# A change to a kernel

A Trainium2 kernel in Tile for eight cores. Each change is traced through the code before it is run; then its result is given, and at the end why.

## The inputs

From the reference program:

~~~python
D_MODEL = 2048
BATCH = 1
SEQ = 512
DEPTH = 1
HEAD_DIM = 64
N_HEADS_A = 16
N_HEADS_B = 16
N_KV_B = 2
REP_B = N_HEADS_B // N_KV_B
D_A = N_HEADS_A * HEAD_DIM
D_B = N_HEADS_B * HEAD_DIM
D_KV_B = N_KV_B * HEAD_DIM
D_MIX = D_A + D_B
IN_COLS = 3 * D_A + D_B + 2 * D_KV_B
N_ALIBI = N_HEADS_A + N_HEADS_B
DILATED_CFG = ((128, 1), (512, 4), (2048, 16))
SWA_WINDOW = 128
BLK = 128
D_FF = -(-(8 * D_MODEL) // (3 * 256)) * 256
EPS = 1e-6
kernel_name = "hybrid_dilated_swa_sink_alibi"
_drawn_inputs = setup_float32
def setup_float32(seed: int = 0) -> dict:
    key = jax.random.key(0)
    ks = jax.random.split(key, 12)
    f32 = jnp.float32
    x = jax.random.normal(ks[0], (BATCH, SEQ, D_MODEL), f32)
    attn_norm = 1.0 + 0.05 * jax.random.normal(ks[1], (DEPTH, D_MODEL), f32)
    w_in = jax.random.normal(ks[2], (DEPTH, D_MODEL, IN_COLS), f32) * D_MODEL ** -0.5
    sinks = 0.5 * jax.random.normal(ks[3], (DEPTH, N_HEADS_B), f32)
    out_norm_a = 1.0 + 0.05 * jax.random.normal(ks[4], (DEPTH, D_A), f32)
    out_norm_b = 1.0 + 0.05 * jax.random.normal(ks[5], (DEPTH, D_B), f32)
    w_out = jax.random.normal(ks[6], (DEPTH, D_MIX, D_MODEL), f32) * D_MIX ** -0.5
    ffn_norm = 1.0 + 0.05 * jax.random.normal(ks[7], (DEPTH, D_MODEL), f32)
    w_gate = jax.random.normal(ks[8], (DEPTH, D_MODEL, D_FF), f32) * D_MODEL ** -0.5
    w_up = jax.random.normal(ks[9], (DEPTH, D_MODEL, D_FF), f32) * D_MODEL ** -0.5
    w_down = jax.random.normal(ks[10], (DEPTH, D_FF, D_MODEL), f32) * D_FF ** -0.5
    final_norm = 1.0 + 0.05 * jax.random.normal(ks[11], (D_MODEL,), f32)
    return {"x": x, "attn_norm": attn_norm, "w_in": w_in, "sinks": sinks,
            "out_norm_a": out_norm_a, "out_norm_b": out_norm_b, "w_out": w_out,
            "ffn_norm": ffn_norm, "w_gate": w_gate, "w_up": w_up, "w_down": w_down,
            "final_norm": final_norm}
def setup_float32(seed=0):
    import zlib
    import numpy as np
    out = dict(_drawn_inputs(seed))
    spreads = {}
    factors = {}
    for name, (base, spread) in spreads.items():
        noise = np.random.default_rng([zlib.crc32(name.encode()), seed]).standard_normal(out[name].shape)
        drawn = base * np.exp(spread * noise) if base else spread * noise
        out[name] = __import__('jax').numpy.asarray(drawn.astype(out[name].dtype))
    for name, factor in factors.items():
        out[name] = (out[name] * factor).astype(out[name].dtype)
    return out
def setup_inputs():
    return {k: jnp.asarray(v).astype(jnp.bfloat16) for k, v in setup_float32(0).items()}
~~~

## The kernel

This version passes the check below.

~~~python
import contextlib
import numpy as np
from concourse import mybir
import concourse.bass as bass
from concourse.masks import make_identity
ALL = ("core_a", "core_b", "hbm")
BF = mybir.dt.bfloat16
F32 = mybir.dt.float32
F32R = mybir.dt.float32r
ACT = mybir.ActivationFunctionType
ALU = mybir.AluOpType
AX = mybir.AxisListType
ET = mybir.EngineType
EPS = 1e-6
NEG = -1e30
D = 2048
def input_shard_spec():
    return {
        "sinks": (None, ALL),
        "out_norm_a": (None, ALL),
        "out_norm_b": (None, ALL),
        "w_out": (None, None, ALL),
        "ffn_norm": (None, ALL),
        "w_gate": (None, None, ALL),
        "w_up": (None, None, ALL),
        "w_down": (None, None, ALL),
        "final_norm": (ALL,),
    }
def tables():
    p = np.arange(128)[:, None]
    j = np.arange(512)[None, :]
    dist = 384 + p - j
    mult = ((dist <= 128).astype(np.float64) + (dist % 4 == 0) + (dist % 16 == 0)) * (dist >= 0)
    lnm = np.where(mult > 0, np.log(np.maximum(mult, 1e-9)), NEG).astype(np.float32)
    idx = np.arange(32, dtype=np.float64)
    s = np.exp2(-8.0 * (idx + 1.0) / 32)
    sa, sb = s[0::2], s[1::2]
    sl = np.stack([[-sa[2 * c], -sa[2 * c + 1], -sb[2 * c], -sb[2 * c + 1]] for c in range(8)])
    return lnm, np.broadcast_to(sl[:, None, :], (8, 128, 4)).astype(np.float32).copy()
def weave(dense, light):
    n, m = len(dense), len(light)
    i = 0
    for j, f in enumerate(light):
        f()
        upto = (j + 1) * n // m
        while i < upto:
            dense[i]()
            i += 1
    while i < n:
        dense[i]()
        i += 1
def kernel(tc, ins, outs):
    nc = tc.nc
    G = [list(range(8))]
    x = ins["x"][0]
    w_in = ins["w_in"][0]
    out = outs[0][0]
    lnm_np, sl_np = tables()
    lnm_d = nc.inline_tensor(lnm_np, name="lnm")
    sl_d = nc.inline_tensor(sl_np, name="slopes")
    def after(later, earlier):
        tc.add_manual_dep(later.ins, earlier.ins.name,
                          mybir.DependencyInfo(mybir.DependencyClass.Sync, mybir.DependencyReason.DATA), reason="order")
    with contextlib.ExitStack() as st:
        st.enter_context(tc.manual_schedule(engines={ET.PE, ET.DVE, ET.Activation, ET.Pool, ET.SP}))
        pool = st.enter_context(tc.sbuf_pool(name="sb", bufs=1))
        rot = st.enter_context(tc.sbuf_pool(name="rot", bufs=3))
        attn_cm = tc.sbuf_pool(name="attn", bufs=1, side="right")
        attn = attn_cm.__enter__()
        psum = st.enter_context(tc.psum_pool(name="ps", bufs=1))
        upl = st.enter_context(tc.sbuf_pool(name="upl", bufs=2))
        early_cm = tc.sbuf_pool(name="early", bufs=1)
        early = early_cm.__enter__()
        nbufs = {"mm": 3, "S": 2, "PT": 2, "po": 1}
        def bank(tag, shape, dt=F32):
            return psum.tile(shape, dt, tag=tag, name=tag, bufs=nbufs[tag])
        GX = pool.tile([128, 4, 8, 260], BF, name="GX")
        G2 = pool.tile([128, 4, 8, 258], BF, name="G2")
        AC = pool.tile([128, 2, 5, 8, 256], BF, name="AC")
        AR = pool.tile([128, 2, 4, 256], BF, name="AR")
        wd = pool.tile([128, 6, 8, 256], BF, name="wd")
        wdf = wd[:].rearrange("p j r f -> p (j r f)")
        acf = AC[:].rearrange("p h j r f -> p (h j r f)")
        xT = wdf[:, 0:8192].rearrange("p (k s) -> p k s", k=16)
        xs = [wdf[:, 8192:10240], wdf[:, 10240:12288], acf[:, 0:2048], acf[:, 2048:4096]]
        wkv = acf[:, 4096:8192].rearrange("p (k c) -> p k c", k=16)
        g2f = G2[:].rearrange("p t r f -> p (t r f)")
        gxf = GX[:].rearrange("p i r f -> p (i r f)")
        cc = st.enter_context(
            tc.collective(replica_groups=G, shared_outs=[t[:] for t in (GX, G2, AC, AR)], sems=26)
        )
        sems = list(cc.sems)
        def bcast(dst, src, pattern, sizes=None):
            sem = sems.pop(0)
            inc = cc.remote_dma_broadcast_einops(dst.bitcast(F32), src.bitcast(F32), remote_sem=sem, repeat=pattern,
                                                 sizes=sizes)
            trig = cc.last_trigger
            cc.wait_inc(sem, inc, acquire=[dst])
            return trig
        xv = x.rearrange("(t p) d -> p t d", p=128)
        wA = [g2f[:, 4128 + 2048 * i:4128 + 2048 * i + 2048].rearrange("p (k c) -> p k c", k=16) for i in range(2)]
        wA.append(acf[:, 16896:18944].rearrange("p (k c) -> p k c", k=16))
        wA.append(acf[:, 10240:12288].rearrange("p (k c) -> p k c", k=16))
        wv = w_in.rearrange("(k p) c -> p k c", p=128)
        gains = early.tile([16, 128], BF, name="gains")
        gain2 = early.tile([4, 128], BF, name="gain2")
        aux = AR[:].rearrange("p h b f -> p (h b f)").bitcast(F32)
        lnm, dist = aux[:, 0:512], aux[:, 512:1024]
        slc = pool.tile([128, 4], F32, name="slc")
        snk = pool.tile([128, 2], BF, name="snk")
        def ld_x(t):
            nc.sync.dma_start(out=xs[t], in_=xv[:, t, :])
        def ld_wa(kc):
            for i in range(3):
                nc.sync.dma_start(out=wA[i][:, 4 * kc:4 * kc + 4, :],
                                  in_=wv[:, 4 * kc:4 * kc + 4, bass.ds(pid * 128 + 1024 * i, 128)])
        nc.scalar.dma_start(out=gains[0:16, :], in_=ins["attn_norm"][0].rearrange("(k p) -> k p", p=128))
        nc.scalar.dma_start(out=gain2[0:1, :], in_=ins["out_norm_a"][:, :])
        nc.scalar.dma_start(out=gain2[1:2, :], in_=ins["out_norm_b"][:, :])
        nc.scalar.dma_start(out=gain2[2:4, :], in_=ins["ffn_norm"][0].rearrange("(k p) -> k p", p=128))
        ld_x(0)
        ld_x(1)
        pid = nc.sync.partition_id()
        ld_wa(0)
        ld_x(2)
        ld_x(3)
        ld_wa(1)
        nc.sync.dma_start(out=slc[:], in_=sl_d[bass.ds(pid, 1), :, :].rearrange("o p f -> (o p) f"))
        nc.sync.dma_start(out=snk[:], in_=ins["sinks"][:, :].to_broadcast([128, 2]))
        ld_wa(2)
        ld_wa(3)
        nc.sync.dma_start(out=lnm[:, 256:512], in_=lnm_d[:, 256:512])
        for kc in range(2):
            nc.sync.dma_start(out=wkv[:, 8 * kc:8 * kc + 8, :], in_=wv[:, 8 * kc:8 * kc + 8, 4096:4352])
        for kc in range(2):
            nc.sync.dma_start(out=wA[3][:, 8 * kc:8 * kc + 8, :],
                              in_=wv[:, 8 * kc:8 * kc + 8, bass.ds(pid * 128 + 3072, 128)])
        nc.sync.dma_start(out=lnm[:, 0:256], in_=lnm_d[:, 0:256])
        wo = pool.tile([128, 16, 256], BF, name="wo")
        xo = pool.tile([128, 4, 256], BF, name="xo")
        gf = pool.tile([128, 256], BF, name="gf")
        def ld_wo(q, gate=None):
            d = nc.sync.dma_start(out=wo[:, 8 * q:8 * q + 8, :],
                                  in_=ins["w_out"][0].rearrange("(k p) c -> p k c", p=128)[:, 8 * q:8 * q + 8, :])
            if gate is not None:
                after(d, gate)
        ld_wo(0)
        wgu = {}
        def ld_up(n, b, gate, p=pool, qs=(0, 1)):
            lo = min(256 * b, 448)
            if (n, b) not in wgu:
                wgu[n, b] = p.tile([128, 16, 256], BF, name=f"{n}{b}", bufs=1)
            for q in qs:
                d = nc.sync.dma_start(out=wgu[n, b][:, 8 * q:8 * q + 8, :],
                                      in_=ins[n][0].rearrange("(k p) c -> p k c", p=128)[:, 8 * q:8 * q + 8, lo:lo + 256])
                after(d, gate)
        warm = pool.tile([128, 512], BF, name="warm")
        nc.vector.memset(warm[:], 0.5)
        idb = pool.tile([128, 128], BF, name="idb")
        make_identity(nc, idb[:])
        idf = pool.tile([128, 128], F32, name="idf")
        make_identity(nc, idf[:])
        onf = pool.tile([128, 128], F32, name="onf")
        nc.vector.memset(onf[:], 1.0)
        onr = pool.tile([128, 128], F32R, name="onr")
        nc.vector.tensor_copy(out=onr[:], in_=onf[:])
        onb = pool.tile([128, 1], BF, name="onb")
        nc.vector.memset(onb[:], 1.0)
        mhalf = pool.tile([128, 4], F32, name="mhalf")
        nc.vector.memset(mhalf[:], -0.5)
        gc = pool.tile([128, 4], F32, name="gc")
        gcb = pool.tile([128, 16], BF, name="gcb")
        gcf = pool.tile([128, 16], F32, name="gcf")
        mhs = pool.tile([128, 1], F32, name="mhs")
        epst = pool.tile([128, 1], F32, name="epst")
        nc.vector.memset(epst[:], EPS)
        def rstd_from(dst, src, n):
            w = int(np.prod(dst.shape[1:]))
            nc.gpsimd.tensor_scalar(out=dst, in0=src, scalar1=1.0 / n, scalar2=EPS, op0=ALU.mult, op1=ALU.add)
            nc.gpsimd.tensor_tensor(out=dst, in0=dst, in1=mhalf[:, 0:w], op=ALU.pow)
        def diag(rstd, n):
            dg = rot.tile([128, n, 128], F32R, name="dg", bufs=2)
            for t in range(n):
                nc.vector.tensor_scalar(out=dg[:, t, :], in0=idf[:], scalar1=rstd[:, t:t + 1], scalar2=None,
                                        op0=ALU.mult)
            return dg
        def bc_diag(dst, dg, n):
            ps = bank("S", [128, 128 * n])
            for t in range(n):
                nc.tensor.matmul(ps[:, t * 128:(t + 1) * 128], onr[:], dg[:, t, :], start=True, stop=True)
            nc.scalar.copy(out=dst, in_=ps[:])
        def bc_rows(dst, rstd, n):
            bc_diag(dst, diag(rstd, n), n)
        nc.gpsimd.iota(dist, pattern=[[-1, 512]], base=384, channel_multiplier=1,
                       allow_small_or_imprecise_dtypes=True)
        mA = [attn.tile([128, 512], F32, name=f"mA{h}") for h in range(2)]
        mB = [attn.tile([128, 256], F32, name=f"mB{h}") for h in range(2)]
        nsk = pool.tile([128, 2], F32, name="nsk")
        LB0 = [attn.tile([128, 129], F32, name=f"LBz{h}") for h in range(2)]
        LB = [[attn.tile([128, 257], F32, name=f"LB{h}{i}") for i in range(2)] for h in range(2)]
        def biases():
            nc.vector.tensor_scalar(out=nsk[:], in0=snk[:], scalar1=-1.0, scalar2=None, op0=ALU.mult)
            for h in range(2):
                nc.vector.tensor_copy(out=LB0[h][:, 128:129], in_=nsk[:, h:h + 1])
                for i in range(2):
                    nc.vector.tensor_copy(out=LB[h][i][:, 256:257], in_=nsk[:, h:h + 1])
                nc.vector.tensor_scalar(out=mB[h][:], in0=dist[:, 256:512], scalar1=slc[:, 2 + h:3 + h], scalar2=None,
                                        op0=ALU.mult)
                nc.gpsimd.affine_select(out=mB[h][:], in_=mB[h][:], compare_op=ALU.is_ge, fill=NEG, base=128,
                                        pattern=[[-1, 256]], channel_multiplier=1)
                nc.gpsimd.affine_select(out=mB[h][:], in_=mB[h][:], compare_op=ALU.is_ge, fill=NEG, base=-1,
                                        pattern=[[1, 256]], channel_multiplier=-1)
        def bias_a(c):
            cs = slice(256 * c, 256 * c + 256)
            for h in range(2):
                nc.vector.scalar_tensor_tensor(out=mA[h][:, cs], in0=dist[:, cs], scalar=slc[:, h:h + 1],
                                               in1=lnm[:, cs], op0=ALU.mult, op1=ALU.add)
        ssq = pool.tile([128, 4, 4], F32, name="ssq")
        rstd1 = pool.tile([128, 4], F32, name="rstd1")
        r1bc = attn.tile([128, 512], F32, name="r1bc")
        qT, kT, vA = [attn.tile([128, 512], BF, name=n) for n in ("qTa", "kTa", "vA")]
        qTb, kTb = [attn.tile([128, 512], BF, name=n) for n in ("qTb", "kTb")]
        vB = attn.tile([128, 256], BF, name="vB")
        acc = {}
        def x_tr(t, kh, act=False, tag="PT"):
            def f():
                tp = bank(tag, [128, 8, 128], BF)
                for k in range(8):
                    nc.tensor.transpose(tp[:, k, :], xs[t][:, (8 * kh + k) * 128:(8 * kh + k + 1) * 128], idb[:])
                if act:
                    for k in range(8):
                        nc.scalar.mul(xT[:, 8 * kh + k, t * 128:(t + 1) * 128], tp[:, k, :],
                                      gcf[:, 8 * kh + k:8 * kh + k + 1])
                    return
                nc.vector.tensor_tensor(out=xT[:, 8 * kh:8 * kh + 8, t * 128:(t + 1) * 128], in0=tp[:],
                                        in1=gcb[:, 8 * kh:8 * kh + 8].unsqueeze(2).to_broadcast([128, 8, 128]),
                                        op=ALU.mult)
            return f
        def x_sq(t, q, n):
            w = D // n
            junk = acf[:, 14848:16896]
            nc.scalar.activation(out=junk[:, 0:w], in_=xs[t][:, q * w:(q + 1) * w], func=ACT.Square,
                                 accum_out=ssq[:, t, q:q + 1])
        def x_rstd(hf, n):
            ts = slice(2 * hf, 2 * hf + 2)
            if n == 1:
                rstd_from(rstd1[:, ts], ssq[:, ts, 0], D)
            else:
                nc.vector.reduce_sum(out=rstd1[:, ts], in_=ssq[:, ts, 0:n], axis=AX.X)
                rstd_from(rstd1[:, ts], rstd1[:, ts], D)
        def qk_a(kc, hf, part=None):
            k0, k1 = {None: (0, 4), 0: (0, 2), 1: (2, 4)}[part]
            def f():
                if kc == 0 and k0 == 0:
                    acc["qk", hf] = bank("mm", [128, 2, 256])
                qk = acc["qk", hf]
                for k in range(4 * kc + k0, 4 * kc + k1):
                    r = xT[:, k, 256 * hf:256 * hf + 256]
                    nc.tensor.matmul(qk[:, 0, :], wA[0][:, k, :], r, start=k == 0, stop=k == 15, skip_group_check=True)
                    nc.tensor.matmul(qk[:, 1, :], wA[1][:, k, :], r, start=False, stop=k == 15, skip_group_check=True)
            return f
        def ev_qk(hf):
            qk = acc["qk", hf]
            hs = slice(256 * hf, 256 * hf + 256)
            nc.vector.scalar_tensor_tensor(out=qT[:, hs], in0=qk[:, 0, :], scalar=0.125, in1=r1bc[:, hs],
                                           op0=ALU.mult, op1=ALU.mult)
            nc.vector.tensor_tensor(out=kT[:, hs], in0=qk[:, 1, :], in1=r1bc[:, hs], op=ALU.mult)
        def v_a(kc, hf, part=None):
            k0, k1 = {None: (0, 4), 0: (0, 2), 1: (2, 4)}[part]
            def f():
                if kc == 0 and k0 == 0:
                    acc["v", hf] = bank("mm", [128, 2, 128])
                v = acc["v", hf]
                for k in range(4 * kc + k0, 4 * kc + k1):
                    for t in range(2):
                        nc.tensor.matmul(v[:, t, :], xT[:, k, 256 * hf + t * 128:256 * hf + (t + 1) * 128],
                                         wA[2][:, k, :], start=(k == 0 and t == 0), stop=k == 15,
                                         skip_group_check=True)
            return f
        def ev_v(hf):
            for t in range(2):
                nc.scalar.mul(vA[:, 256 * hf + t * 128:256 * hf + (t + 1) * 128], acc["v", hf][:, t, :],
                              rstd1[:, 2 * hf + t:2 * hf + t + 1])
        wg = acf[:, 12288:14336].rearrange("p (k i c) -> p k i c", k=16, i=2)
        xg = acf[:, 8192:10240].rearrange("p (k c) -> p k c", k=16)
        KVR = acf[:, 18944:20480].rearrange("p (r f) -> p r f", r=8)
        rg = pool.tile([128, 1], F32, name="rg")
        kk = early.tile([128, 2, 64], BF, name="kk")
        kvs = early.tile([128, 192], BF, name="kvs")
        def kv_prep(kc):
            ks = slice(8 * kc, 8 * kc + 8)
            for i in range(2):
                nc.gpsimd.tensor_copy(out=wg[:, ks, i, :], in_=wkv[:, ks, bass.ds(grp * 64 + 128 * i, 64)])
        def kv_x():
            nc.gpsimd.tensor_copy(out=xg, in_=xT[:, :, bass.ds(tok * 128, 128)])
        def kv_mm(k0):
            def f():
                if k0 == 0:
                    acc["kv"] = bank("mm", [128, 128])
                for k in range(k0, k0 + 8):
                    nc.tensor.matmul(acc["kv"][:], xg[:, k, :], wg[:, k, :, :].rearrange("p a b -> p (a b)"),
                                     start=k == 0, stop=k == 15)
            return f
        def kv_ev():
            p = acc["kv"]
            nc.vector.tensor_scalar(out=kk[:], in0=p[:, 0:64].unsqueeze(1).to_broadcast([128, 2, 64]),
                                    scalar1=rg[:], scalar2=None, op0=ALU.mult)
            nc.scalar.mul(kvs[:, 128:192], p[:, 64:128], rg[:])
        def kv_send():
            tp = bank("PT", [128, 128], BF)
            nc.tensor.transpose(tp[:], kk[:].rearrange("p a b -> p (a b)"), idb[:])
            nc.vector.tensor_copy(out=kvs[:, 0:128], in_=tp[:])
            bcast(KVR, kvs[:], "R p f -> S p R f")
        def kv_recv():
            nc.gpsimd.tensor_copy(out=kTb[:].rearrange("p (t f) -> p t f", t=4), in_=KVR[:, bass.ds(grp * 4, 4), 0:128])
            nc.gpsimd.tensor_copy(out=vB[:].rearrange("p (t f) -> p t f", t=4), in_=KVR[:, bass.ds(grp * 4, 4), 128:192])
        def q_b(c, hf):
            def f():
                hs = slice(256 * hf, 256 * hf + 256)
                if c == 0:
                    acc["qb"] = bank("mm", [128, 256])
                for k in range(4 * c, 4 * c + 4):
                    nc.tensor.matmul(acc["qb"][:], wA[3][:, k, :], xT[:, k, hs], start=k == 0, stop=k == 15)
                if c == 3:
                    nc.vector.scalar_tensor_tensor(out=qTb[:, hs], in0=acc["qb"][:], scalar=0.125, in1=r1bc[:, hs],
                                                   op0=ALU.mult, op1=ALU.mult)
            return f
        trig = {}
        def attention(is_a, hf):
            q, k, v = (qT, kT, vA) if is_a else (qTb, kTb, vB)
            go, gcol = (0, 0) if is_a else (2, 1)
            st8 = {}
            def s1(t):
                def f():
                    k0 = 0 if is_a else max(0, t - 1)
                    nb = t + 1 - k0
                    nk = nb * 128
                    nm = rot.tile([128, 2], F32, name="nm", bufs=4)
                    ss = rot.tile([128, 2], F32, name="ss", bufs=4)
                    sps, Ls, Ps = [], [], []
                    for h in range(2):
                        hp = slice(64 * h, 64 * h + 64)
                        sp = bank("S", [128, 512])
                        nc.tensor.matmul(sp[:, 0:nk], q[hp, t * 128:(t + 1) * 128], k[hp, k0 * 128:k0 * 128 + nk],
                                         start=True, stop=True)
                        sps.append(sp)
                    for h in range(2):
                        if is_a:
                            L = attn.tile([128, 512], F32, name="L", bufs=3)
                            bias, init, ne = mA[h][:, 512 - nk:512], 3e38, nk
                        else:
                            L = LB0[h] if t == 0 else LB[h][t % 2]
                            bias, init, ne = mB[h][:, 256 - nk:256], nsk[:, h:h + 1], nk + 1
                        nc.vector.tensor_tensor_reduce(out=L[:, 0:nk], in0=sps[h][:, 0:nk], in1=bias, scale=-1.0,
                                                       scalar=init, op0=ALU.add, op1=ALU.min,
                                                       accum_out=nm[:, h:h + 1])
                        P = attn.tile([128, 513], BF, name="P", bufs=4)
                        nc.scalar.activation(out=P[:, 0:ne], in_=L[:, 0:ne], func=ACT.Exp, bias=nm[:, h:h + 1],
                                             scale=-1.0, accum_out=ss[:, h:h + 1])
                        Ps.append(P)
                    st8[t] = (k0, nb, nk, Ps, ss)
                return f
            def s1b(t):
                def f():
                    k0, nb, nk, Ps, ss = st8[t]
                    nc.vector.reciprocal(out=ss[:], in_=ss[:])
                    Pns = []
                    for h in range(2):
                        Pn = attn.tile([128, 512], BF, name="Pn", bufs=4)
                        nc.vector.tensor_scalar(out=Pn[:, 0:nk], in0=Ps[h][:, 0:nk], scalar1=ss[:, h:h + 1],
                                                scalar2=None, op0=ALU.mult)
                        Pns.append(Pn)
                    st8[t] = (k0, nb, nk, Pns)
                return f
            def s2(t):
                def f():
                    k0, nb, nk, Ps = st8[t]
                    pt = bank("PT", [128, 2, nk], BF)
                    for h in range(2):
                        for b in range(nb):
                            nc.tensor.transpose(pt[:, h, b * 128:(b + 1) * 128], Ps[h][:, b * 128:(b + 1) * 128], idb[:])
                    pts = attn.tile([128, 2, 512], BF, name="pts", bufs=2)
                    (nc.scalar.copy if t == 3 and is_a else nc.vector.tensor_copy)(out=pts[:, :, 0:nk], in_=pt[:])
                    st8[t] = (k0, nb, pts)
                return f
            def s3(t):
                def f():
                    k0, nb, pts = st8[t]
                    if t % 2 == 0:
                        st8["sq"] = attn.tile([128, 256], BF, name="sq", bufs=2)
                        st8["sd"] = attn.tile([128, 2, 130], BF, name="sd", bufs=4)
                    sq, sd = st8["sq"], st8["sd"]
                    po = bank("po", [128, 128])
                    for h in range(2):
                        hp = slice(64 * h, 64 * h + 64)
                        for b in range(nb):
                            kb = k0 + b
                            vv = (v[:, kb * 128 + 64 * h:kb * 128 + 64 * h + 64] if is_a
                                  else v[:, kb * 64:kb * 64 + 64])
                            nc.tensor.matmul(po[hp, :], vv, pts[:, h, b * 128:(b + 1) * 128], start=b == 0,
                                             stop=b == nb - 1)
                    i = t % 2
                    nc.scalar.activation(out=sq[:, 128 * i:128 * i + 128], in_=po[:], func=ACT.Square)
                    nc.scalar.mul(sd[:, i, 0:128], po[:], gc[:, gcol:gcol + 1])
                return f
            def s4():
                sq, sd = st8["sq"], st8["sd"]
                pq = bank("po", [128, 2])
                for i in range(2):
                    nc.tensor.matmul(pq[:, i:i + 1], sq[:, 128 * i:128 * i + 128], onb[:], start=True, stop=True)
                trig[is_a, hf] = nc.scalar.copy(out=sd[:, :, 128:130].bitcast(F32).rearrange("p t o -> p (t o)"),
                                                in_=pq[:])
                gw = GX[:, go + hf, :, :]
                bcast(gw, sd[:].rearrange("p t f -> p (t f)"), "R p f -> S p R f")
            return {"s1": s1, "s1b": s1b, "s2": s2, "s3": s3, "s4": s4}
        x1 = pool.tile([128, 4, 256], F32, name="x1")
        rab = pool.tile([128, 2, 4], F32, name="rab")
        def w_out(hf):
            st8 = {}
            def part(t, i):
                def f():
                    if i == 1:
                        st8[1, t] = bank("mm", [128, 256])
                    elif t % 2 == 0:
                        st8[0] = bank("mm", [128, 2, 256])
                    dst = st8[1, t][:] if i == 1 else st8[0][:, t % 2, :]
                    for r in range(8):
                        o = 130 * (t % 2)
                        nc.tensor.matmul(dst, GX[:, 2 * i + hf, r, o:o + 128], wo[:, 8 * i + r, :], start=r == 0,
                                         stop=r == 7)
                return f
            def stats(i):
                def f():
                    for t in (2 * hf, 2 * hf + 1):
                        o = 130 * (t % 2) + 128
                        nc.vector.reduce_sum(out=rab[:, i, t:t + 1],
                                             in_=GX[:, 2 * i + hf, :, o:o + 2].bitcast(F32).rearrange("p r o -> p (r o)"), axis=AX.X)
                    ts = slice(2 * hf, 2 * hf + 2)
                    rstd_from(rab[:, i, ts], rab[:, i, ts], 1024)
                return f
            def fin_a(t):
                def f():
                    nc.vector.scalar_tensor_tensor(out=x1[:, t, :], in0=st8[0][:, t % 2, :], scalar=rab[:, 0, t:t + 1],
                                                   in1=xo[:, t, :], op0=ALU.mult, op1=ALU.add)
                return f
            def finx(t):
                def f():
                    x1b = rot.tile([128, 256], BF, name="x1b", bufs=2)
                    nc.vector.scalar_tensor_tensor(out=x1b[:], in0=st8[1, t][:], scalar=rab[:, 1, t:t + 1],
                                                   in1=x1[:, t, :], op0=ALU.mult, op1=ALU.add)
                    st8["x", t] = x1b
                return f
            def fint(t):
                def f():
                    x1b = st8["x", t]
                    s2 = rot.tile([128, 258], BF, name="s2", bufs=4)
                    junk = rot.tile([128, 256], BF, name="junk", bufs=2)
                    nc.scalar.activation(out=junk[:, 0:256], in_=x1b[:], func=ACT.Square,
                                         accum_out=s2[:, 256:258].bitcast(F32))
                    tp = bank("S" if t == 1 else "PT", [128, 256], BF)
                    for c in range(2):
                        nc.tensor.transpose(tp[:, c * 128:(c + 1) * 128], x1b[:, c * 128:(c + 1) * 128], idb[:])
                    for c in range(2):
                        if hf == 0:
                            g = nc.scalar.mul(s2[:, c * 128:(c + 1) * 128], tp[:, c * 128:(c + 1) * 128], gc[:, 2 + c:3 + c])
                        else:
                            g = nc.vector.tensor_scalar(out=s2[:, c * 128:(c + 1) * 128], in0=tp[:, c * 128:(c + 1) * 128],
                                                    scalar1=gc[:, 2 + c:3 + c], scalar2=None, op0=ALU.mult)
                    trig["x1", t] = g
                    bcast(G2[:, t, :, :], s2[:], "R p f -> S p R f")
                return f
            def finr(t):
                nc.vector.scalar_tensor_tensor(out=x1[:, t, :], in0=st8[1, t][:], scalar=rab[:, 1, t:t + 1],
                                               in1=x1[:, t, :], op0=ALU.mult, op1=ALU.add)
            a, b = 2 * hf, 2 * hf + 1
            return {"A": [part(a, 0), part(b, 0)], "SA": stats(0), "FA": [fin_a(a), fin_a(b)], "SB": stats(1),
                    "B": [part(a, 1), part(b, 1)], "X": [finx(a), finx(b)], "T": [fint(a), fint(b)],
                    "R": lambda: (finr(a), finr(b))}
        rstd2 = pool.tile([128, 4], F32, name="rstd2")
        r2bc = pool.tile([128, 2, 256], F32, name="r2bc")
        def up_stats(hf):
            for t in (2 * hf, 2 * hf + 1):
                nc.vector.reduce_sum(out=rstd2[:, t:t + 1],
                                     in_=G2[:, t, :, 256:258].bitcast(F32).rearrange("p r o -> p (r o)"), axis=AX.X)
            ts = slice(2 * hf, 2 * hf + 2)
            rstd_from(rstd2[:, ts], rstd2[:, ts], D)
            box = []
            return (lambda: box.append(diag(rstd2[:, ts], 2))), (lambda: bc_diag(r2bc[:, hf, :], box[0], 2))
        def up(j, hf):
            st8 = {}
            def rhs(k):
                return G2[:, 2 * hf:2 * hf + 2, k // 2, (k % 2) * 128:(k % 2) * 128 + 128]
            def mm(i, k0):
                def f():
                    if i == 0 and k0 == 0:
                        st8["p"] = bank("mm", [128, 2, 256] if j < 5 else [128, 1, 256])
                    lo = 64 if j == 4 else (j % 2) * 128
                    w = wgu["wr"] if j == 5 else wgu[("w_gate", "w_up")[i], j // 2]
                    for k in range(k0, k0 + 8):
                        lw = w[:, k, :] if j == 5 else w[:, k, lo:lo + 128]
                        nc.tensor.matmul(st8["p"][:, i, :].rearrange("p (t f) -> p t f", t=2), lw, rhs(k),
                                         start=k == 0, stop=k == 15)
                return f
            def mt(i, t):
                def f():
                    if t == 0 and i == 0:
                        st8["p"] = bank("mm", [128, 2, 256])
                    for k in range(16):
                        nc.tensor.matmul(st8["p"][:, i, t * 128:t * 128 + 128], wgu[("w_gate", "w_up")[i], 0][:, k, 0:128],
                                         G2[:, t, k // 2, (k % 2) * 128:(k % 2) * 128 + 128], start=k == 0,
                                         stop=k == 15)
                return f
            def fin():
                p = st8["p"]
                n = 128 if j < 5 else 64
                sl = upl.tile([128, 256], BF, name="sl")
                ac = upl.tile([128, 256], BF, name="ac", bufs=3)
                if j < 5:
                    gs = upl.tile([128, 2, 256], F32, name="gs")
                    nc.vector.tensor_tensor(out=gs[:], in0=p[:],
                                            in1=r2bc[:, hf:hf + 1, :].to_broadcast([128, 2, 256]), op=ALU.mult)
                    g, u = gs[:, 0, :], gs[:, 1, :]
                else:
                    gs = upl.tile([128, 2, 256], F32, name="gs")
                    nc.vector.tensor_tensor(out=gs[0:64, 0, :], in0=p[0:64, 0, :], in1=r2bc[0:64, hf, :], op=ALU.mult)
                    nc.vector.tensor_tensor(out=gs[0:64, 1, :], in0=p[64:128, 0, :], in1=r2bc[64:128, hf, :],
                                            op=ALU.mult)
                    g, u = gs[0:64, 0, :], gs[0:64, 1, :]
                nc.scalar.activation(out=sl[0:n], in_=g, func=ACT.Silu)
                nc.vector.tensor_tensor(out=ac[0:n], in0=sl[0:n], in1=u, op=ALU.mult)
                if j < 5:
                    bcast(AC[:, hf, j, :, :], ac[:], "R p f -> S p R f")
                else:
                    bcast(AR[:, hf, :, :], ac[0:64], "R (a b) f -> S (R a) b f", {"a": 16, "b": 4})
            ps = [mm(0, 0), mm(0, 8)] + ([mm(1, 0), mm(1, 8)] if j < 5 else [])
            if (j, hf) == (0, 0):
                ps = [mt(0, 0), mt(1, 0), mt(0, 1), mt(1, 1)]
            return ps + [fin]
        rf = pool.tile([128, 4], F32, name="rf")
        def down(t, hs=(0,)):
            ts = slice((t % 2) * 128, (t % 2) * 128 + 128)
            for h in hs:
                c0, w = ((0, 192), (192, 64))[h] if t == 3 else (0, 256)
                cs = slice(c0, c0 + w)
                pd = bank("mm", [128, w])
                for j in range(5):
                    for r in range(8):
                        nc.tensor.matmul(pd[:], AC[:, t // 2, j, r, ts], wd[:, j, r, cs], start=(j == 0 and r == 0),
                                         stop=False)
                for b in range(4):
                    nc.tensor.matmul(pd[:], AR[:, t // 2, b, ts], wd[:, 5, b, cs], start=False, stop=b == 3)
                x2 = lp.tile([128, w], F32, name=f"x2{w}")
                s3 = lp.tile([128, w + 2], BF, name=f"s3{w}")
                ds, ss = (slice(2, w + 2), slice(0, 2)) if w == 192 else (slice(0, w), slice(w, w + 2))
                nc.vector.tensor_tensor(out=x2[:], in0=pd[:], in1=x1[:, t, cs], op=ALU.add)
                junk = rot.tile([128, 256], BF, name="junk", bufs=2)
                trig["sq", t] = nc.scalar.activation(out=junk[:, 0:w], in_=x2[:], func=ACT.Square,
                                                     accum_out=s3[:, ss].bitcast(F32))
                nc.vector.tensor_tensor(out=s3[:, ds], in0=x2[:], in1=gf[:, cs], op=ALU.mult)
                xr = gxf[:, 2064 * t:2064 * t + (2080 if t == 3 else 2064)].rearrange("p (r f) -> p r f", r=8)
                dst = xr if t < 3 else xr[:, :, 0:194] if h == 0 else xr[:, :, 194:260]
                bcast(dst, s3[:], "R p f -> S p R f")
        def finish(t):
            r = rf[:, t:t + 1]
            if t < 3:
                xr = gxf[:, 2064 * t:2064 * t + 2064].rearrange("p (r f) -> p r f", r=8)
                nc.vector.reduce_sum(out=r, in_=xr[:, :, 256:258].bitcast(F32).rearrange("p r o -> p (r o)"), axis=AX.X)
            else:
                xr = gxf[:, 6192:8272].rearrange("p (r f) -> p r f", r=8)
                xf = gxf[:, 6192:8272].bitcast(F32).rearrange("p (r f) -> p r f", r=8)
                nc.vector.reduce_sum(out=r, in_=xf[:, :, 0:130:129], axis=AX.XY)
            nc.scalar.activation(out=r, in_=r, func=ACT.Sqrt, scale=1.0 / D, bias=epst[:])
            nc.vector.reciprocal(out=r, in_=r)
        def finish_out(t):
            r = rf[:, t:t + 1]
            w = 258 if t < 3 else 260
            xr = gxf[:, 2064 * t:2064 * t + 8 * w].rearrange("p (r f) -> p r f", r=8)
            d = 0 if t < 3 else 2
            n = 1 if t < 3 else 4
            for g in range(n):
                ot = lp.tile([128, 8 // n, 256], BF, name=f"ot{n}", bufs=max(2, n))
                nc.vector.tensor_scalar(out=ot[:], in0=xr[:, 8 // n * g:8 // n * g + 8 // n, d:d + 256], scalar1=r,
                                        scalar2=None, op0=ALU.mult)
                last = nc.sync.dma_start(out=out[t * 128:(t + 1) * 128, 2048 // n * g:2048 // n * g + 2048 // n],
                                         in_=ot[:].rearrange("p r c -> p (r c)"))
            return last
        def dummy(n):
            def f():
                ps = bank("po", [128, 512])
                for _ in range(n):
                    nc.tensor.matmul(ps[:], warm[:, 0:128], warm[:], start=True, stop=True)
            return f
        ppid = nc.gpsimd.partition_id()
        grp = ppid // 4
        tok = ppid % 4
        dummy(6)()
        gps = bank("S", [128, 16], BF)
        nc.tensor.transpose(gps[:], gains[:], idb[0:16, 0:16])
        nc.vector.tensor_copy(out=gcb[:], in_=gps[:])
        nc.vector.tensor_copy(out=gcf[:], in_=gps[:])
        x_tr(0, 0)()
        x_tr(0, 1, True, "S")()
        x_tr(1, 0)()
        x_tr(1, 1, False, "S")()
        x_sq(0, 0, 1)
        x_sq(1, 0, 1)
        qk_a(0, 0)()
        v_a(0, 0)()
        x_rstd(0, 1)
        x_tr(2, 0)()
        x_tr(2, 1, False, "S")()
        x_tr(3, 0, True)()
        x_tr(3, 1, False, "S")()
        x_sq(2, 0, 1)
        gps2 = bank("po", [128, 4], BF)
        nc.tensor.transpose(gps2[:], gain2[:], idb[0:4, 0:4])
        nc.vector.tensor_copy(out=gc[:], in_=gps2[:])
        kv_x()
        dg0 = diag(rstd1[:, 0:2], 2)
        biases()
        qk_a(1, 0)()
        v_a(1, 0)()
        qk_a(0, 1)()
        bc_diag(r1bc[:, 0:256], dg0, 2)
        x_sq(3, 0, 1)
        x_rstd(1, 1)
        qk_a(2, 0)()
        v_a(2, 0)()
        nc.gpsimd.tensor_copy(out=rg[:], in_=rstd1[:, bass.ds(tok, 1)])
        kv_prep(0)
        kv_prep(1)
        qk_a(3, 0)()
        ev_qk(0)
        bias_a(1)
        v_a(3, 0)()
        ev_v(0)
        A = [attention(True, h) for h in range(2)]
        B = [attention(False, h) for h in range(2)]
        w0, w1 = w_out(0), w_out(1)
        def S(X, n, t):
            X[t // 2][n](t)()
        qk_a(1, 1)()
        S(A, "s1", 0)
        qk_a(2, 1, 0)()
        S(A, "s1", 1)
        qk_a(2, 1, 1)()
        S(A, "s1b", 0)
        qk_a(3, 1, 0)()
        S(A, "s2", 0)
        S(A, "s1b", 1)
        kv_mm(0)()
        S(A, "s3", 0)
        S(A, "s2", 1)
        kv_mm(8)()
        kv_ev()
        S(A, "s3", 1)
        qk_a(3, 1, 1)()
        kv_send()
        dg1 = diag(rstd1[:, 2:4], 2)
        q_b(0, 0)()
        A[0]["s4"]()
        ld_wo(1, trig[True, 0])
        nc.sync.dma_start(out=xo[:], in_=xv[:, :, bass.ds(pid * 256, 256)])
        ld_up("w_gate", 0, trig[True, 0])
        q_b(1, 0)()
        bc_diag(r1bc[:, 256:512], dg1, 2)
        bias_a(0)
        q_b(2, 0)()
        q_b(3, 0)()
        kv_recv()
        v_a(0, 1)()
        S(B, "s1", 0)
        v_a(1, 1)()
        S(B, "s1", 1)
        S(B, "s1b", 0)
        v_a(2, 1)()
        v_a(3, 1)()
        S(B, "s2", 0)
        S(B, "s1b", 1)
        q_b(0, 1)()
        S(B, "s3", 0)
        ev_v(1)
        S(B, "s2", 1)
        ev_qk(1)
        q_b(1, 1)()
        S(B, "s3", 1)
        q_b(2, 1)()
        B[0]["s4"]()
        ld_up("w_up", 0, trig[False, 0])
        nc.sync.dma_start(out=gf[:], in_=ins["final_norm"][:].rearrange("(o c) -> o c", o=1).to_broadcast([128, 256]))
        S(A, "s1", 2)
        w0["SA"]()
        w0["A"][0]()
        S(A, "s1", 3)
        w0["A"][1]()
        w0["B"][0]()
        w0["SB"]()
        w0["FA"][0]()
        w0["FA"][1]()
        S(A, "s1b", 2)
        w0["B"][1]()
        w0["X"][0]()
        w0["X"][1]()
        w0["T"][0]()
        q_b(3, 1)()
        w0["T"][1]()
        ld_up("w_gate", 1, trig["x1", 1])
        S(A, "s1b", 3)
        S(A, "s2", 2)
        S(A, "s2", 3)
        S(A, "s3", 2)
        S(B, "s1", 2)
        U = {(j, h): up(j, h) for h in range(2) for j in range(6)}
        u = U[0, 0]
        u[0]()
        S(A, "s3", 3)
        S(B, "s1", 3)
        w0["R"]()
        S(B, "s1b", 2)
        u[1]()
        A[1]["s4"]()
        ld_up("w_up", 1, trig[True, 1])
        us = up_stats(0)
        u[2]()
        S(B, "s2", 2)
        S(B, "s1b", 3)
        u[3]()
        us[0]()
        S(B, "s3", 2)
        S(B, "s2", 3)
        us[1]()
        w1["SA"]()
        w1["A"][0]()
        S(B, "s3", 3)
        nc.scalar.activation(out=mhs[:], in_=onf[:, 0:1], func=ACT.Silu)
        w1["A"][1]()
        B[1]["s4"]()
        u[4]()
        w1["FA"][0]()
        w1["FA"][1]()
        u = U[1, 0]
        u[0]()
        u[1]()
        early_cm.__exit__(None, None, None)
        attn_cm.__exit__(None, None, None)
        lp = st.enter_context(tc.sbuf_pool(name="lp", bufs=2, side="right", reuse_waits="tile"))
        wgu["wr"] = wr = lp.tile([128, 16, 128], BF, name="wr", bufs=1)
        ld_up("w_gate", 2, trig[False, 1], lp)
        ld_up("w_up", 2, trig[False, 1], lp)
        u[2]()
        w1["SB"]()
        u[3]()
        u[4]()
        w1["B"][0]()
        w1["B"][1]()
        w1["X"][0]()
        w1["X"][1]()
        u = U[2, 0]
        u[0]()
        w1["T"][0]()
        w1["T"][1]()
        w1["R"]()
        for f in u[1:]:
            f()
        nc.gpsimd.tensor_copy(out=wr[:, :, 0:64], in_=wgu["w_gate", 2][:, :, 192:256])
        nc.gpsimd.tensor_copy(out=wr[:, :, 64:128], in_=wgu["w_up", 2][:, :, 192:256])
        wdv = ins["w_down"][0].rearrange("(r f) c -> r f c", r=8)
        for r in range(8):
            d = nc.sync.dma_start(out=wd[:, 0:5, r, :], in_=wdv[r, 0:640, :].rearrange("(j p) c -> p j c", p=128))
            after(d, trig["x1", 3])
        for r in range(8):
            d = nc.sync.dma_start(out=wd[16 * r:16 * r + 16, 5, 0:4, :],
                                  in_=wdv[r, 640:704, :].rearrange("(a b) c -> a b c", b=4))
        for j in range(3, 6):
            for f in U[j, 0]:
                f()
            if j == 3:
                us = up_stats(1)
                us[0]()
            if j == 4:
                us[1]()
        for j in range(6):
            for f in U[j, 1]:
                f()
        nc.scalar.activation(out=mhs[:], in_=onf[:, 0:1], func=ACT.Sqrt)
        down(0)
        down(1)
        finish(0)
        finish_out(0)
        down(2)
        finish(1)
        finish_out(1)
        down(3, (0,))
        finish(2)
        down(3, (1,))
        after(finish_out(2), trig["sq", 3])
        finish(3)
        finish_out(3)
~~~

## The check

Each version is built for the chip and then run in the instruction-level simulator with its race detector on. The run must end, and the outputs must be finite and agree with the reference within bounds. A version can fail by a data race, a semaphore race, a deadlock, NaN or inf, wrong values, a read of memory that it has not written, or a refusal by the build. The simulator fills memory that was never written with NaN and refuses most reads of bytes that still belong to an earlier tile. Tile gives a tile its slot at its first write; tiles of one tag take their slots in the order in which the code first writes them, while other ready work may be reordered; a deadlock over slots is found when the kernel is built.

## Change 1, to the kernel above

~~~diff
--- before.py
+++ after.py
@@ -154,8 +154,8 @@
                 d = nc.sync.dma_start(out=wgu[n, b][:, 8 * q:8 * q + 8, :],
                                       in_=ins[n][0].rearrange("(k p) c -> p k c", p=128)[:, 8 * q:8 * q + 8, lo:lo + 256])
                 after(d, gate)
-        warm = pool.tile([128, 512], BF, name="warm")
-        nc.vector.memset(warm[:], 0.5)
+        warm = wdf[:, 7680:8192]
+        nc.vector.memset(warm, 0.5)
         idb = pool.tile([128, 128], BF, name="idb")
         make_identity(nc, idb[:])
         idf = pool.tile([128, 128], F32, name="idf")
@@ -218,9 +218,14 @@
         ssq = pool.tile([128, 4, 4], F32, name="ssq")
         rstd1 = pool.tile([128, 4], F32, name="rstd1")
         r1bc = attn.tile([128, 512], F32, name="r1bc")
-        qT, kT, vA = [attn.tile([128, 512], BF, name=n) for n in ("qTa", "kTa", "vA")]
-        qTb, kTb = [attn.tile([128, 512], BF, name=n) for n in ("qTb", "kTb")]
-        vB = attn.tile([128, 256], BF, name="vB")
+        qT, kT, qTb = [attn.tile([128, 512], BF, name=n) for n in ("qTa", "kTa", "qTb")]
+        kTb = [attn.tile([128, 512], BF, name=f"kTb{h}") for h in range(2)]
+        vA, vB = [attn.tile([128, 4, 192], BF, name=n) for n in ("vA", "vB")]
+        def zeros():
+            nc.gpsimd.memset(vA[:], 0.0)
+            nc.gpsimd.memset(vB[:], 0.0)
+            nc.gpsimd.memset(kTb[0][64:128, :], 0.0)
+            nc.gpsimd.memset(kTb[1][0:64, :], 0.0)
         acc = {}
         def x_tr(t, kh, act=False, tag="PT"):
             def f():
@@ -279,7 +284,8 @@
             return f
         def ev_v(hf):
             for t in range(2):
-                nc.scalar.mul(vA[:, 256 * hf + t * 128:256 * hf + (t + 1) * 128], acc["v", hf][:, t, :],
+                nc.scalar.mul(vA[:, 2 * hf + t, :].rearrange("p (a b) -> p a b", a=3)[:, 0:3:2, :],
+                              acc["v", hf][:, t, :].rearrange("p (a b) -> p a b", a=2),
                               rstd1[:, 2 * hf + t:2 * hf + t + 1])
         wg = acf[:, 12288:14336].rearrange("p (k i c) -> p k i c", k=16, i=2)
         xg = acf[:, 8192:10240].rearrange("p (k c) -> p k c", k=16)
@@ -311,9 +317,14 @@
             nc.tensor.transpose(tp[:], kk[:].rearrange("p a b -> p (a b)"), idb[:])
             nc.vector.tensor_copy(out=kvs[:, 0:128], in_=tp[:])
             bcast(KVR, kvs[:], "R p f -> S p R f")
-        def kv_recv():
-            nc.gpsimd.tensor_copy(out=kTb[:].rearrange("p (t f) -> p t f", t=4), in_=KVR[:, bass.ds(grp * 4, 4), 0:128])
-            nc.gpsimd.tensor_copy(out=vB[:].rearrange("p (t f) -> p t f", t=4), in_=KVR[:, bass.ds(grp * 4, 4), 128:192])
+        def kv_recv(hf):
+            ts = slice(2 * hf, 2 * hf + 2)
+            src = KVR[:, bass.ds(grp * 4 + 2 * hf, 2), :]
+            for h in range(2):
+                hp = slice(64 * h, 64 * h + 64)
+                nc.gpsimd.tensor_copy(out=kTb[h][hp, :].rearrange("p (t f) -> p t f", t=4)[:, ts, :],
+                                      in_=src[hp, :, 0:128])
+            nc.gpsimd.tensor_copy(out=vB[:, ts, 64:128], in_=src[:, :, 128:192])
         def q_b(c, hf):
             def f():
                 hs = slice(256 * hf, 256 * hf + 256)
@@ -341,8 +352,9 @@
                     for h in range(2):
                         hp = slice(64 * h, 64 * h + 64)
                         sp = bank("S", [128, 512])
-                        nc.tensor.matmul(sp[:, 0:nk], q[hp, t * 128:(t + 1) * 128], k[hp, k0 * 128:k0 * 128 + nk],
-                                         start=True, stop=True)
+                        ks = slice(k0 * 128, k0 * 128 + nk)
+                        lq, rk = (q[hp], k[hp, ks]) if is_a else (q[:], k[h][:, ks])
+                        nc.tensor.matmul(sp[:, 0:nk], lq[:, t * 128:(t + 1) * 128], rk, start=True, stop=True)
                         sps.append(sp)
                     for h in range(2):
                         if is_a:
@@ -391,14 +403,15 @@
                         st8["sd"] = attn.tile([128, 2, 130], BF, name="sd", bufs=4)
                     sq, sd = st8["sq"], st8["sd"]
                     po = bank("po", [128, 128])
+                    tiled = is_a and t == 3
                     for h in range(2):
-                        hp = slice(64 * h, 64 * h + 64)
+                        hp = slice(64 * h, 64 * h + 64) if tiled else slice(0, 128)
+                        o = (128 if tiled else 64) * h if is_a else 64 - 64 * h
+                        w = 64 if tiled else 128
                         for b in range(nb):
-                            kb = k0 + b
-                            vv = (v[:, kb * 128 + 64 * h:kb * 128 + 64 * h + 64] if is_a
-                                  else v[:, kb * 64:kb * 64 + 64])
-                            nc.tensor.matmul(po[hp, :], vv, pts[:, h, b * 128:(b + 1) * 128], start=b == 0,
-                                             stop=b == nb - 1)
+                            nc.tensor.matmul(po[hp, :], v[:, k0 + b, o:o + w], pts[:, h, b * 128:(b + 1) * 128],
+                                             start=b == 0 and (tiled or h == 0),
+                                             stop=b == nb - 1 and (tiled or h == 1))
                     i = t % 2
                     nc.scalar.activation(out=sq[:, 128 * i:128 * i + 128], in_=po[:], func=ACT.Square)
                     nc.scalar.mul(sd[:, i, 0:128], po[:], gc[:, gcol:gcol + 1])
@@ -540,7 +553,7 @@
         def down(t, hs=(0,)):
             ts = slice((t % 2) * 128, (t % 2) * 128 + 128)
             for h in hs:
-                c0, w = ((0, 192), (192, 64))[h] if t == 3 else (0, 256)
+                c0, w = ((0, 160), (160, 96))[h] if t == 3 else (0, 256)
                 cs = slice(c0, c0 + w)
                 pd = bank("mm", [128, w])
                 for j in range(5):
@@ -551,14 +564,14 @@
                     nc.tensor.matmul(pd[:], AR[:, t // 2, b, ts], wd[:, 5, b, cs], start=False, stop=b == 3)
                 x2 = lp.tile([128, w], F32, name=f"x2{w}")
                 s3 = lp.tile([128, w + 2], BF, name=f"s3{w}")
-                ds, ss = (slice(2, w + 2), slice(0, 2)) if w == 192 else (slice(0, w), slice(w, w + 2))
+                ds, ss = (slice(2, w + 2), slice(0, 2)) if w == 160 else (slice(0, w), slice(w, w + 2))
                 nc.vector.tensor_tensor(out=x2[:], in0=pd[:], in1=x1[:, t, cs], op=ALU.add)
                 junk = rot.tile([128, 256], BF, name="junk", bufs=2)
                 trig["sq", t] = nc.scalar.activation(out=junk[:, 0:w], in_=x2[:], func=ACT.Square,
                                                      accum_out=s3[:, ss].bitcast(F32))
                 nc.vector.tensor_tensor(out=s3[:, ds], in0=x2[:], in1=gf[:, cs], op=ALU.mult)
                 xr = gxf[:, 2064 * t:2064 * t + (2080 if t == 3 else 2064)].rearrange("p (r f) -> p r f", r=8)
-                dst = xr if t < 3 else xr[:, :, 0:194] if h == 0 else xr[:, :, 194:260]
+                dst = xr if t < 3 else xr[:, :, 0:162] if h == 0 else xr[:, :, 162:260]
                 bcast(dst, s3[:], "R p f -> S p R f")
         def finish(t):
             r = rf[:, t:t + 1]
@@ -588,10 +601,11 @@
             def f():
                 ps = bank("po", [128, 512])
                 for _ in range(n):
-                    nc.tensor.matmul(ps[:], warm[:, 0:128], warm[:], start=True, stop=True)
+                    nc.tensor.matmul(ps[:], warm[:, 0:128], warm, start=True, stop=True)
             return f
         ppid = nc.gpsimd.partition_id()
         grp = ppid // 4
+        zeros()
         tok = ppid % 4
         dummy(6)()
         gps = bank("S", [128, 16], BF)
@@ -667,7 +681,8 @@
         bias_a(0)
         q_b(2, 0)()
         q_b(3, 0)()
-        kv_recv()
+        kv_recv(0)
+        kv_recv(1)
         v_a(0, 1)()
         S(B, "s1", 0)
         v_a(1, 1)()
@@ -700,13 +715,13 @@
         S(A, "s1b", 2)
         w0["B"][1]()
         w0["X"][0]()
+        S(A, "s1b", 3)
         w0["X"][1]()
         w0["T"][0]()
         q_b(3, 1)()
+        S(A, "s2", 2)
         w0["T"][1]()
         ld_up("w_gate", 1, trig["x1", 1])
-        S(A, "s1b", 3)
-        S(A, "s2", 2)
         S(A, "s2", 3)
         S(A, "s3", 2)
         S(B, "s1", 2)
~~~

### Trace

1. Hunks in order.
   - `warm` becomes the view `wdf[:, 7680:8192]` of `wd`.
   - `kTb` becomes two [128,512] tiles. `vA` and `vB` become [128,4,192]. `zeros()` memsets `vA`, `vB` and one half of each `kTb` tile.
   - `ev_v` writes column blocks 0 and 2 of each `vA` tile.
   - `kv_recv(hf)` copies two token tiles per call.
   - `s1` uses all 128 partitions for B, and `s3` accumulates both heads into one `po` region unless A with t=3.
   - `down`/`dst` split t=3 as 160+96 instead of 192+64.
   - `dummy` reads the view, and `zeros()` is called after `grp`.
   - `kv_recv` is called twice.
   - `S(A,"s1b",3)` and `S(A,"s2",2)` move earlier.

2. `warm`. `xT` is `wdf[:, 0:8192]` viewed with k=16 and s=512, so columns 7680:8192 are exactly k=15. Could the warm-up matmuls read transposed x, or could x be overwritten by 0.5? `nc.vector.memset(warm, 0.5)` is written before `dummy(6)()`, the only reader. The first writer of k=15 is `x_tr(0, 1, True, "S")()`, after the dummies. These are accesses to one tile `wd`, so Tile orders ACT's write behind PE's reads. All four t blocks of k=15 are rewritten by the `x_tr(t, 1)` calls before `qk_a(3, ...)` reads k=15. `xs[0]` starts at 8192, so the x loads do not touch the view.

3. Space, per partition with 32-byte padding. The old kernel is near the limit, so it is added up.
   - `pool` without `warm`: GX 16640, G2 16512, AC 40960, AR 4096, wd 24576, wo 8192, xo 2048, gf 512, four gate/up tiles 32768, x1 4096, r2bc 2048, identities and ones 1792, and small tiles 576 make 154816.
   - `rot`: dg 2048, nm 128, ss 128, x1b 1024, s2 2176 and junk 1024 make 6528.
   - `upl`: 1024+1536+4096 = 6656. `early`: 256+256+256+384 = 1152.
   - `attn` before: 40896. Now `vA` adds 512, `vB` adds 1024 and a second `kTb` adds 1024, giving 43456.

   The total is 212608. The Trainium skill's SBUF page gives about 208 KiB usable on trn2, about 212,800, so about 200 bytes remain. The margin is thin, but dropping the 1024-byte `warm` tile keeps it positive. After the exit, `lp` holds wr 4096, two weight tiles 16384, x2 4096, s3 2240 and ot 12288 = 39104, below what `attn` and `early` gave back. The new widths pad to 352+224 where the old padded to 416+160, so the s3 sum stays equal.

4. A's values. `ev_v` writes `[:, 0:3:2, :]` of (a=3, b=64), columns 0:64 and 128:192, from a [128,2,64] source; the shapes agree. Columns 64:128 stay zero from `nc.gpsimd.memset(vA[:], 0.0)`. The layout is [v0 | 0 | v1].
   - Untiled h=0: o=0, w=128 gives [v0|0].
   - Untiled h=1: o=64 gives [0|v1].
   - Tiled t=3: o=0 and 128, w=64 give v0 and v1.

   Does the memset land before the ACT write? It precedes it in code on the same tile, so Tile puts the wait between Pool and ACT.

5. B's values. `vB` is [0 | v | 0], because `kv_recv` fills 64:128. For h=0, o=64 gives [v|0]; for h=1, o=0 gives [0|v]. Both slices end inside 192.

6. PSUM accumulation in `s3`. At t=0 untiled for A, nb=1: h=0 has start True and stop False, h=1 has start False and stop True. At B t=1, nb=2: only h=0 b=0 starts and only h=1 b=1 stops. Can the second head accumulate on stale bits? The PSUM page of the Trainium skill says a first matmul clears the bits of the bank over the quadrants it writes. Here the start matmul writes all 128 partitions, sets its columns, and the remaining matmuls add. A head's zero columns add 0 to the other half, since P is finite. At t=3 of A each head starts its own group on partitions 0:64 and 64:128, which are different quadrants.

7. B's scores. `kk` repeats K twice, so after the transpose partitions 0:64 and 64:128 of KVR both hold K^T. `kTb[0]` gets rows 0:64 and a zero 64:128; `kTb[1]` gets rows 64:128 and a zero 0:64. The four row blocks cover each tile, so no unwritten byte is read. A contraction over 128 partitions with `q[:]` keeps only head h's rows. `k[h][:, ks]` at t=3 is k0=2, nk=256, ks 256:512, inside the tile. For A, `q[hp]` and `k[hp, ks]` are the old operands.

8. `kv_recv`. The index is `grp * 4 + 2 * hf` with length 2; at grp=1, hf=1 it is 6:8, inside r=8. The destination tiles `ts` match hf. Partition starts are 0 and 64 on both sides, and Pool touches only SBUF. Both calls precede `S(B, "s1", 0)`. The GPSIMD cores run loosely, but each copied partition belongs to the same core as its memset, and Tile tracks the overlap anyway.

   Could a later remote write into AC reach KVR (18944:20480, inside h=1, j=4) before the second copy reads it? The sender's U[4,1] needs G2 t=2,3 from every core, which need GX of B hf=1 from every core, which needs this copy. That chain closes it.

9. The t=3 split. First piece: w=160, s3 has 162 columns, statistics 0:2, data 2:162, and `dst` is 0:162. Second: w=96, 98 columns, data 0:96, statistics 96:98, and `dst` is 162:260. The statistic therefore lands at 258:260, F32 element 129. `finish` reads `0:130:129`, elements 0 and 129. `finish_out` reads 2:258, the 160+96 data columns. The `w == 160` test agrees with the tuple. Offset 162 is even and both widths are even, so the F32 bitcasts hold. Semaphore use is unchanged, one broadcast per piece.

10. Reordering. `s1b` order is still 2 then 3, and `Pn` with 4 buffers holds both pairs. Their predecessors were read by B's s2(0) and s2(1), issued earlier. PT, two slots, is now taken by T[0], s2(2), s2(3), since T[1] with t=1 uses "S". s2(3) waits for T[0]'s ACT reads, already issued. "S" for T[1] reuses a bank read by s1(3)'s DVE reduction, also earlier. `pts` slots come free at B s3(0) and s3(1), earlier too. Can any wait point forward on an engine? Each release named here precedes its request in code, so no cycle forms. `P` and `ss` of tile 3 exist from `S(A, "s1", 3)` before the moved call.

11. Remaining names: no use of the old `kTb[:]` or two-dimensional `vA` is left. `zeros()` follows the tile definitions, and its Pool memsets need no earlier data. The `lp` waits fall on attention tiles whose last readers are in code before the exit, so the shifted layout adds no forward wait.

12. Weighing. No fault follows from the traced lines. The riskiest new access is the full-width `po` accumulation through the zero columns, closed by `start=b == 0 and (tiled or h == 0)` together with the `vA`/`vB` memsets. The remaining exposure is the space margin of about 200 bytes and the build's handling of a slice taken of a runtime-indexed view. The forecast is that the check is passed.

Verdict before the run: it passes the check (chance of passing: 88 in 100).

### Result

The version passed the check.

## Why change 1 passed

A near version failed with a data race:

~~~text
concourse.bass_interp.WorkerRaceCondition: Worker process crashed during simulation: 1 (exit code 1), 3 (exit code 1), 4 (exit code 1), 5 (exit code 1), 6 (exit code 1), 7 (exit code 1), 8 (exit code 1)
Worker 1 raised bass_rust.RaceCondition: Multi-core race on GX_114: prior op issued by core 0, current op issued by core 1 (detected on core 0)
WRITE(GX_114) without proper synchronization with prior op READ(GX_114) which is core 0 PE instruction #12, but this WRITE is only synchronized with core 0 PE instructions through #0.
[cut]
~~~

From that version to this one:

~~~diff
--- before.py
+++ after.py
@@ -155,5 +155,5 @@
                                       in_=ins[n][0].rearrange("(k p) c -> p k c", p=128)[:, 8 * q:8 * q + 8, lo:lo + 256])
                 after(d, gate)
-        warm = gxf[:, 0:512]
+        warm = wdf[:, 7680:8192]
         nc.vector.memset(warm, 0.5)
         idb = pool.tile([128, 128], BF, name="idb")
~~~

The likeliest break was the moved warm-up operand. The decisive rule is in the kernel's code: `shared_outs=[t[:] for t in (GX, G2, AC, AR)]` lists the buffers other cores may write. `wd` is not among them, so `warm = wdf[:, 7680:8192]` can be touched only by this core. There Tile orders the memset, the `dummy` reads and the later `xT` writes of k=15.

The near version took `warm = gxf[:, 0:512]`, inside `GX[:, 0, :, :]`. That block is the target of `A[0]["s4"]()`, whose `bcast(gw, ...)` pushes from every core. Core 1 reaches that push without needing anything from core 0 that follows its `dummy` reads: `kv_recv` comes later in the code, and A's first scores use local data. So nothing tells core 1 that core 0's PE has finished reading.

The message says this: a WRITE to GX issued by core 1, against a READ by "core 0 PE instruction #12", synchronised "only ... through #0". The message does not name the read, but the only PE reads of GX in the code are the matmuls of `dummy`, which come first on PE, and those of `w_out`, which come far later. Columns 260:512 of the view lie in `GX[:, 0, 1, :]`, the slot that core 1 fills. On the receiving core `cc.wait_inc(sem, inc, acquire=[dst])` only declares that the semaphore will gain a count: that core's later reads and writes of `dst` wait for it, and no sender is held back.

The zero-padded `po` accumulation also holds: the starting matmul covers all 128 partitions.

On a chip. No chip run of this version is shown, and a pass in the simulator leaves that open.

The trace in hindsight. The forecast was right. Step 2 decided the key hunk, but it closed only the local order on `wd`. It never set the view against `shared_outs`, the line that separates this version from the racing one, and step 12 ranked the `po` accumulation as riskiest.

Step 8 has false words: "each copied partition belongs to the same core as its memset". That holds for `vB` only; the `kTb` copies write rows 0:64 and 64:128, which their own tile's memset does not touch.

The recounted sums agree: 154816, 6528, 6656, 1152 and 43456 make 212608, leaving about 200 bytes of about 212,800. The pass settles both doubts left in step 12: the space fits, and the slice of the runtime-indexed view builds.

To carry over. When a scratch operand is moved into a view of an existing buffer in a multi-core kernel, check whether that buffer is in `shared_outs`, and if so whether every remote sender into those bytes must wait for the local reads.
